# Re-ordering the token-tile loop that builds the operand sums of x while the first products run (Entry.run and Parts)

A Trainium2 kernel in Tile, reviewed for correctness before it was run.

## The reference

~~~python
import jax, jax.numpy as jnp
from jax import lax
import numpy as np
D_MODEL = 1024
BATCH = 1
SEQ = 1024
DEPTH = 1
HEAD_DIM = 64
HEADS_PER_GROUP = 4
DILATED_GROUPS = ((128, 1), (512, 4), (2048, 16))
N_GROUPS = len(DILATED_GROUPS)
N_ATTN_HEADS = N_GROUPS * HEADS_PER_GROUP
ATTN_WIDTH = N_ATTN_HEADS * HEAD_DIM
ATTN_OUT_WIDTH = HEADS_PER_GROUP * HEAD_DIM
ROT_DIM = HEAD_DIM // 4
ROPE_THETA = 500000.0
BLOCK = 128
POOL_WINDOWS = (2, 4, 8, 16)
POOL_GROUP_WIDTH = 128
POOL_WIDTH = len(POOL_WINDOWS) * POOL_GROUP_WIDTH
N_BRANCHES = 2
IN_WIDTH = 3 * ATTN_WIDTH + POOL_WIDTH + N_BRANCHES * D_MODEL
D_FF = 2816
RMS_EPS = 1e-6
kernel_name = "hybrid_dilated_attn_pool_macaron_block"
def rms_norm(x, g):
    xf = x.astype(jnp.float32)
    y = xf * lax.rsqrt(jnp.mean(xf * xf, axis=-1, keepdims=True) + RMS_EPS)
    return (y * g.astype(jnp.float32)).astype(x.dtype)
def swiglu(x, w1, w3, w2):
    return (jax.nn.silu(x @ w1) * (x @ w3)) @ w2
def rope_tables(seq):
    pos = jnp.arange(seq, dtype=jnp.float32)
    inv = ROPE_THETA ** (-jnp.arange(0, ROT_DIM, 2, dtype=jnp.float32) / ROT_DIM)
    ang = pos[:, None] * inv[None, :]
    return jnp.cos(ang), jnp.sin(ang)
def apply_partial_rope(x, cos, sin):
    xf = x.astype(jnp.float32)
    half = ROT_DIM // 2
    x1, x2 = xf[..., :half], xf[..., half:ROT_DIM]
    c, s = cos[None, :, None, :], sin[None, :, None, :]
    out = jnp.concatenate([x1 * c - x2 * s, x2 * c + x1 * s, xf[..., ROT_DIM:]], axis=-1)
    return out.astype(x.dtype)
def dilated_window_attention(q, k, v, window, dilation):
    B, S, H, Dh = q.shape
    r = dilation
    L = S // r
    n_back = window // r
    nb = -(-L // BLOCK)
    Lp = nb * BLOCK
    def to_blocks(t):
        t = t.reshape(B, L, r, H, Dh).transpose(0, 2, 1, 3, 4)
        t = jnp.pad(t, ((0, 0), (0, 0), (0, Lp - L), (0, 0), (0, 0)))
        return t.reshape(B, r, nb, BLOCK, H, Dh)
    def band(t):
        prev = jnp.pad(t[:, :, :-1], ((0, 0), (0, 0), (1, 0), (0, 0), (0, 0), (0, 0)))
        return jnp.concatenate([prev, t], axis=3)
    qb = to_blocks(q)
    kk = band(to_blocks(k))
    vv = band(to_blocks(v))
    s = jnp.einsum('brnqhd,brnkhd->brnhqk', qb, kk).astype(jnp.float32) * (Dh ** -0.5)
    qi = jnp.arange(BLOCK)[:, None]
    kj = jnp.arange(2 * BLOCK)[None, :]
    dist = qi + BLOCK - kj
    key_pos = (jnp.arange(nb)[:, None, None] - 1) * BLOCK + kj[None]
    allowed = (dist >= 0)[None] & (dist <= n_back)[None] & (key_pos >= 0)
    s = jnp.where(allowed[None, None, :, None], s, -jnp.inf)
    m = jnp.max(s, axis=-1, keepdims=True)
    p = jnp.exp(s - m)
    l = jnp.sum(p, axis=-1, keepdims=True)
    o = jnp.einsum('brnhqk,brnkhd->brnqhd', p, vv.astype(jnp.float32)) / jnp.swapaxes(l, 3, 4)
    lse = (m + jnp.log(l))[..., 0]
    o = o.reshape(B, r, Lp, H, Dh)[:, :, :L].transpose(0, 2, 1, 3, 4).reshape(B, S, H, Dh)
    lse = lse.transpose(0, 1, 2, 4, 3).reshape(B, r, Lp, H)[:, :, :L].transpose(0, 2, 1, 3).reshape(B, S, H)
    return o, lse
def dilated_mixture_attention(q, k, v):
    B, S = q.shape[:2]
    cos, sin = rope_tables(S)
    q = apply_partial_rope(q, cos, sin)
    k = apply_partial_rope(k, cos, sin)
    outs, lses = [], []
    for g, (window, dilation) in enumerate(DILATED_GROUPS):
        hs = slice(g * HEADS_PER_GROUP, (g + 1) * HEADS_PER_GROUP)
        o, lse = dilated_window_attention(q[:, :, hs], k[:, :, hs], v[:, :, hs], window, dilation)
        outs.append(o)
        lses.append(lse)
    alpha = jax.nn.softmax(jnp.stack(lses, axis=0), axis=0)
    o = jnp.sum(alpha[..., None] * jnp.stack(outs, axis=0), axis=0)
    return o.reshape(B, S, ATTN_OUT_WIDTH).astype(v.dtype)
def multiscale_pool(p, w_pool, pool_scale):
    B, S, C = p.shape
    pf = p.astype(jnp.float32)
    cs0 = jnp.concatenate([jnp.zeros((B, 1, C), jnp.float32), jnp.cumsum(pf, axis=1)], axis=1)
    outs = []
    for gi, win in enumerate(POOL_WINDOWS):
        cs = slice(gi * POOL_GROUP_WIDTH, (gi + 1) * POOL_GROUP_WIDTH)
        c = cs0[..., cs]
        lagged = jnp.pad(c[:, :S - win + 1], ((0, 0), (win - 1, 0), (0, 0)))
        cnt = jnp.minimum(jnp.arange(1, S + 1), win).astype(jnp.float32)[None, :, None]
        outs.append((c[:, 1:] - lagged) / cnt - pf[..., cs])
    d = jnp.stack(outs, axis=2).astype(p.dtype)
    y = jnp.einsum('bsgc,gcd->bsgd', d, w_pool).reshape(B, S, C)
    return y * pool_scale
def setup_inputs(seed: int = 0) -> dict:
    key = jax.random.key(seed)
    ks = jax.random.split(key, 20)
    f32 = jnp.float32
    def nrm(k, shape, fan_in):
        return jax.random.normal(k, shape, f32) * (fan_in ** -0.5)
    def gain(k, shape):
        return 1.0 + 0.02 * jax.random.normal(k, shape, f32)
    L = DEPTH
    return {
        "x": jax.random.normal(ks[0], (BATCH, SEQ, D_MODEL), f32),
        "ffn1_norm": gain(ks[1], (L, D_MODEL)),
        "ffn1_w1": nrm(ks[2], (L, D_MODEL, D_FF), D_MODEL),
        "ffn1_w3": nrm(ks[3], (L, D_MODEL, D_FF), D_MODEL),
        "ffn1_w2": nrm(ks[4], (L, D_FF, D_MODEL), D_FF),
        "mix_norm": gain(ks[5], (L, D_MODEL)),
        "w_in": nrm(ks[6], (L, D_MODEL, IN_WIDTH), D_MODEL),
        "w_branch_attn": nrm(ks[7], (L, ATTN_OUT_WIDTH, D_MODEL), ATTN_OUT_WIDTH),
        "w_branch_pool": nrm(ks[8], (L, POOL_WIDTH, D_MODEL), POOL_WIDTH),
        "pool_w": nrm(ks[9], (L, len(POOL_WINDOWS), POOL_GROUP_WIDTH, POOL_GROUP_WIDTH), POOL_GROUP_WIDTH),
        "pool_scale": gain(ks[10], (L, POOL_WIDTH)),
        "w_out": nrm(ks[11], (L, D_MODEL, D_MODEL), D_MODEL),
        "ffn2_norm": gain(ks[12], (L, D_MODEL)),
        "ffn2_w1": nrm(ks[13], (L, D_MODEL, D_FF), D_MODEL),
        "ffn2_w3": nrm(ks[14], (L, D_MODEL, D_FF), D_MODEL),
        "ffn2_w2": nrm(ks[15], (L, D_FF, D_MODEL), D_FF),
        "final_norm": gain(ks[16], (D_MODEL,)),
    }
def reference(x, ffn1_norm, ffn1_w1, ffn1_w3, ffn1_w2, mix_norm, w_in, w_branch_attn, w_branch_pool,
              pool_w, pool_scale, w_out, ffn2_norm, ffn2_w1, ffn2_w3, ffn2_w2, final_norm):
    B, S, D = x.shape
    h = x
    for l in range(DEPTH):
        h = h + 0.5 * swiglu(rms_norm(h, ffn1_norm[l]), ffn1_w1[l], ffn1_w3[l], ffn1_w2[l])
        u = rms_norm(h, mix_norm[l])
        proj = u @ w_in[l]
        o = 0
        q = proj[..., o:o + ATTN_WIDTH].reshape(B, S, N_ATTN_HEADS, HEAD_DIM); o += ATTN_WIDTH
        k = proj[..., o:o + ATTN_WIDTH].reshape(B, S, N_ATTN_HEADS, HEAD_DIM); o += ATTN_WIDTH
        v = proj[..., o:o + ATTN_WIDTH].reshape(B, S, N_ATTN_HEADS, HEAD_DIM); o += ATTN_WIDTH
        pz = proj[..., o:o + POOL_WIDTH]; o += POOL_WIDTH
        gates = jax.nn.sigmoid(proj[..., o:o + N_BRANCHES * D_MODEL].reshape(B, S, N_BRANCHES, D_MODEL))
        y_attn = dilated_mixture_attention(q, k, v) @ w_branch_attn[l]
        y_pool = multiscale_pool(pz, pool_w[l], pool_scale[l]) @ w_branch_pool[l]
        merged = gates[:, :, 0] * y_attn + gates[:, :, 1] * y_pool
        h = h + merged @ w_out[l]
        h = h + 0.5 * swiglu(rms_norm(h, ffn2_norm[l]), ffn2_w1[l], ffn2_w3[l], ffn2_w2[l])
    return rms_norm(h, final_norm)
_drawn_inputs = setup_inputs
def setup_inputs(seed=0):
    import zlib
    import numpy as np
    out = dict(_drawn_inputs(seed))
    spreads = {}
    factors = {'ffn1_norm': 6.117,
     'mix_norm': 5.766,
     'pool_scale': 17.093,
     'ffn2_norm': 24.269,
     'final_norm': 8.19}
    for name, (base, spread) in spreads.items():
        noise = np.random.default_rng([zlib.crc32(name.encode()), seed]).standard_normal(out[name].shape)
        drawn = base * np.exp(spread * noise) if base else spread * noise
        out[name] = __import__('jax').numpy.asarray(drawn.astype(out[name].dtype))
    for name, factor in factors.items():
        out[name] = (out[name] * factor).astype(out[name].dtype)
    return out
~~~

## The kernel before

This version passed the check below.

Parts that the change does not touch are left out, as marked.

~~~python
import math
from contextlib import ExitStack
import numpy as np
import concourse.bass as bass
import concourse.tile as tile
from concourse import mybir
from concourse._compat import with_exitstack
F32 = mybir.dt.float32
F32R = mybir.dt.float32r
AF = mybir.ActivationFunctionType
OP = mybir.AluOpType
AX = mybir.AxisListType
P = 128
S = 1024
D = 1024
NT = S // P
KT = D // P
DFF = 2816
NFT = DFF // P
EPS = 1e-6
HALF = 512
HD = 64
SC = HD ** -0.5
GROUPS = 3
HPAIRS = 2
POOL_WINDOWS = (2, 4, 8, 16)
NEG = -1.0e30
RAW_BUFS = 7
TMP_BUFS = 3
# ... lines 30 to 36 left out
class Stream:
    def __init__(self, nc, pool):
        self.nc, self.pool = nc, pool
        self.pieces, self.tiles = [], {}
# ... lines 41 to 46 left out
    def load(self):
        while self.n_loaded < self.end and self.room():
# ... lines 49 to 51 left out
            t = self.pool.tile([P, 1024], F32, tag="raw", bufs=RAW_BUFS, name=f"raw{j}") if not place else place[0](f"raw{j}")
# ... lines 53 to 72 left out
NPAIR = NFT // 2
PAIRS = [slice(j, min(j + 2, NPAIR)) for j in range(0, NPAIR, 2)]
APART = (13, 14, 22, 23, 37, 38)
class Product:
    def __init__(self, left, right, loads, drops, to):
        self.left, self.right, self.loads, self.drops, self.to = left, right, loads, drops, to
DOWN = [
# ... lines 80 to 87 left out
MIX = []
# ... lines 89 to 93 left out
AHEAD = 4
# ... lines 95 to 127 left out
):
    nc = tc.nc
    ve, ac, gp, pe = nc.vector, nc.scalar, nc.gpsimd, nc.tensor
    def sbuf(name, side="left", bufs=1):
        return tc.tile_pool(name=name, bufs=bufs, side=side, reuse_waits="tile")
# ... lines 133 to 135 left out
    psum = ctx.enter_context(tc.tile_pool(name="psum", bufs=4, space=bass.MemoryType.PSUM))
    dram = ctx.enter_context(tc.tile_pool(name="dram", bufs=1, space=bass.MemoryType.DRAM))
    def bank(tag, name):
        return psum.tile([P, HALF], F32, tag=tag, name=name)
    def tmp(name):
        return keep.tile([P, 1024], F32, tag="tmp", bufs=TMP_BUFS, name=name)
    def row(name):
        return keep.tile([P, 1024], F32, tag="raw", bufs=RAW_BUFS, name=name)
    def h_tile(name):
        return keep.tile([P, D], F32, tag="h", bufs=NT, name=name)
    consts.tile([P, 24], F32, name="pad")
    ident = consts.tile([P, P], F32, name="ident")
    ones = consts.tile([P, P], F32, name="ones")
    mhalf = consts.tile([P, 1], F32, name="mhalf")
    consts.tile([P, 32], F32, name="pad2")
# ... lines 151 to 153 left out
    h_dram = [[dram.tile([P, D], F32, name=f"h{i}_dram{t}") for t in range(NT)] for i in range(2)]
    def load_gain(src, name):
        t = keep.tile([P, D], F32, tag="gain", bufs=1, name=f"gain_{name}")
# ... lines 157 to 188 left out
    LATE = [([(pool_w, (512,))], None, 512)] + [([(w_ab[d], (768,))], None, 768) for d in range(KT)]
# ... lines 190 to 195 left out
    late_w = [dram.tile([P, 2, late[2]], F32, name=f"late_w{i}") for i, late in enumerate(LATE)]
# ... lines 197 to 206 left out
    def squares(t, out):
        inv[t] = small.tile([P, 2], F32, tag="nst", name=f"nst_{t}")
        ac.activation(out, h[t], AF.Square, accum_out=inv[t][:, 0:1])
    def inverse(t):
        st = inv[t]
        ve.tensor_scalar(st[:, 0:1], st[:, 0:1], 1.0 / D, EPS, op0=OP.mult, op1=OP.add)
        gp.tensor_tensor(st[:, 1:2], st[:, 0:1], mhalf, op=OP.pow)
    def scaled(t, out, gain):
        ve.scalar_tensor_tensor(out, h[t], inv.pop(t)[:, 1:2], gain, op0=OP.mult, op1=OP.mult)
# ... lines 216 to 223 left out
    SUMS = ("t4", "b22", "b11", "t2", "b21", "t3", "t1")
    LOWS, HIGHS = slice(0, HALF), slice(HALF, S)
    def sums_of_x(pool, name, order, **kw):
        return {
            s: tuple(pool.tile([P, 4, HALF], F32R, name=f"x{part}_{s}_{name}", **kw) for part in ("hi", "lo"))
            for s in order
        }
    class Sevens:
        def __init__(self, name, X, fw, fs=None):
            self.name, self.X, self.fw, self.fs = name, X, fw, fs or fw
            self.n_lo = 0
            self.terms = (0, 1, 2)
            self.led = {}
        def half_tile(self, tag, n):
            return self.fs.tile([P, HALF], F32, tag=tag, bufs=4, name=f"{tag}_{self.name}{n}")
        def split(self, src, n, eng=None):
            w = self.fw.tile([P, 2, HALF], F32R, tag="wc", bufs=4, name=f"wc_{self.name}{n}")
            ac.activation(w[:, 0], src, AF.Copy)
            self.n_lo += 1
            eng = eng or (ve if self.n_lo % 3 == 0 else gp)
            eng.tensor_tensor(w[:, 1], src, w[:, 0].bitcast(F32), op=OP.subtract)
            return w
        def product(self, p, w, x, start=True):
            hi, lo = self.X[x]
            order = [(k, q) for q in self.terms for k in range(4)]
            for n, (k, q) in enumerate(order):
                r = slice(k * P, (k + 1) * P)
                a, b = three((w[:, 0, r], w[:, 1, r]), (hi[:, k, :], lo[:, k, :]))[q]
                pe.matmul(p, a, b, start=(start and n == 0), stop=(n == 11), skip_group_check=not start)
    ORDER = (1, 6, 2, 7, 5, 4, 3)
    class Quad:
        def __init__(self, sv, n):
            self.sv, self.n = sv, n
            self.a = []
            self.bank, self.w, self.src = {}, {}, {}
            self.s1 = None
        def get(self):
            r = raws.get()
            self.a += [r[:, :HALF], r[:, HALF:]]
        def operand(self, m, eng=None):
            self.summed(m)
            self.w[m] = self.sv.split(self.src.pop(m), f"{self.n}{m}", eng)
        def summed(self, m, whole=True, eng=ve):
            if m in self.src:
                return
            if not self.a or (m not in (1, 2) and len(self.a) == 2):
                self.get()
            a11, a12 = self.a[:2]
            a21, a22 = self.a[2:] or (None, None)
            n, half_tile = self.n, self.sv.half_tile
            if m == 1:
                src = a11
# ... lines 276 to 279 left out
            elif m == 6:
                if self.s1 is None:
                    self.s1 = half_tile("s", f"{n}1")
                    ve.tensor_tensor(self.s1, a21, a22, op=OP.add)
                if not whole:
                    return
                self.s2 = half_tile("s", f"{n}2")
                eng.tensor_tensor(self.s2, self.s1, a11, op=OP.subtract)
                src = self.s2
            elif m == 7:
                src = half_tile("s", f"{n}3")
                ve.tensor_tensor(src, a11, a21, op=OP.subtract)
            elif m == 5:
                src = self.s1
            else:
                src = half_tile("s", f"{n}4")
                ve.tensor_tensor(src, a12, self.s2, op=OP.subtract)
            self.src[m] = src
        def run(self, m, back=True):
            if m not in self.w:
                self.operand(m)
            w, n = self.w.pop(m), self.n
            x = {1: "b11", 2: "b21", 3: "b22", 4: "t4", 5: "t1", 6: "t2", 7: "t3"}[m]
            key = {1: "x", 2: "x", 5: "v", 3: "v"}.get(m, m)
            first = key not in self.bank
            if first:
                self.bank[key] = bank("mm" if key in ("x", "v") else "acc", f"u_{self.sv.name}{n}{m}")
            self.sv.product(self.bank[key], w, x, start=first)
            if m == 3 and back:
                raws.back(2)
            return self.bank[key]
    class Rows:
        def __init__(self, X, what, src, t, tag="acc", p=None, eng=ac):
            q = t % 4
            self.hi, self.lo = (v[:, :, q * P:(q + 1) * P] for v in X[what])
            p = self.flat = bank(tag, f"x_{what}_{t}") if p is None else p
            self.p = p.rearrange("p (k q) -> p k q", k=4)
            for k in range(4):
                pe.transpose(self.p[:, k, :], src[:, k * P:(k + 1) * P], ident)
            if eng is ac:
                ac.activation(self.hi, self.p, AF.Copy)
            else:
                eng.tensor_copy(self.hi, self.p)
        def lower(self):
            ve.tensor_tensor(self.lo, self.p, self.hi.bitcast(F32), op=OP.subtract)
        def keep(self, dst):
            ac.activation(dst.rearrange("p (k q) -> p k q", k=4), self.p, AF.Copy)
    class Parts:
        def __init__(self, X, what, src, t):
            q = t % 4
            self.hi, self.lo = (v[:, :, q * P:(q + 1) * P] for v in X[what])
            self.src = src.rearrange("p (k q) -> p k q", k=4)
            ac.activation(self.hi, self.src, AF.Copy)
        def lower(self, eng=ve):
            eng.tensor_tensor(self.lo, self.src, self.hi.bitcast(F32), op=OP.subtract)
    class Entry:
        def __init__(self, sv, todo, low, more):
            self.sv, self.todo, self.low, self.more = sv, todo, low, more
            self.banks = {}
        def operand(self, i):
            if i < len(self.todo):
                self.todo[i][0].operand(self.todo[i][1], gp)
        def out(self, i):
            self.todo[i][2](self.todo[i][1], self.banks.pop(i))
        def product(self, i):
            self.banks[i] = self.todo[i][0].run(self.todo[i][1])
        def run(self, high, after, first=0):
            X = self.sv.X
            def scaled_rows(t):
                return high(t, 1)
            def first_less(p12, t):
                t1 = self.sv.half_tile("s", f"t1_{t}")
                ve.tensor_tensor(t1, p12, self.low[t - 4][:, LOWS], op=OP.subtract)
                return t1
            def second(s, t1, t2):
                ve.tensor_tensor(t2, s.flat, t1, op=OP.subtract)
            def third(t2, p, t):
                ve.tensor_tensor(p, t2, self.low[t - 4][:, LOWS], op=OP.subtract)
            def fourth(t2, t):
                ve.tensor_tensor(t2, t2, self.low[t - 4][:, HIGHS], op=OP.subtract)
            def turned(y, t):
                p12 = bank("acc", f"x_b12_{t}")
                for j in range(4):
                    c = slice(j * P, (j + 1) * P)
                    pe.transpose(p12[:, c], y[:, c], ident)
                return p12
            y = scaled_rows(4)
            for t in range(4, NT - 1):
                i = first + 2 * (t - 4)
                k = i + 1
                self.product(i)
                self.operand(i + 2)
                high(t + 1, 0)
                s = Rows(X, "b22", y[:, HIGHS], t)
                self.out(i)
                p12 = turned(y, t)
                t1 = first_less(p12, t)
                r1 = Parts(X, "t1", t1, t)
                t2 = bank("acc", f"x_t2_{t}")
                s.lower()
                second(s, t1, t2)
                r1.lower(gp)
                self.product(k)
                y = scaled_rows(t + 1)
                self.operand(k + 2)
                r2 = Parts(X, "t2", t2, t)
                third(t2, p12, t)
                r3 = Parts(X, "t3", p12, t)
                r2.lower()
                r3.lower()
                self.out(k)
                after(t)
                fourth(t2, t)
                if t < NT - 2:
                    r4 = Parts(X, "t4", t2, t)
                    if t > 4:
                        self.more(0, 1)
                    r4.lower()
            t = NT - 1
            i, k = i + 2, k + 2
            self.product(i)
            p12 = turned(y, t)
            s = Rows(X, "b22", y[:, HIGHS], t, "mm")
            t1 = first_less(p12, t)
            r4 = Parts(X, "t4", t2, t - 1)
            self.more(0, 2)
            t2 = bank("acc", f"x_t2_{t}")
            second(s, t1, t2)
            r4.lower()
            r2 = Parts(X, "t2", t2, t)
            third(t2, p12, t)
            r3 = Parts(X, "t3", p12, t)
            self.more(0)
            r2.lower()
            r3.lower()
            self.product(k)
            self.out(i)
            r1 = Parts(X, "t1", t1, t)
            self.more(1)
            r1.lower()
            fourth(t2, t)
            r4 = Parts(X, "t4", t2, t)
            s.lower()
            r4.lower()
            self.out(k)
            after(t)
    class Pair:
        def __init__(self, sv, j, sums, early=False, spare=False):
            self.sv, self.j, self.sums = sv, j, sums
            self.place_of = [h_tile if spare else tmp, h_tile if early else tmp]
            self.u2 = (lambda n: h_tile(f"u2_{n}")[:, :HALF]) if spare else (lambda n: sv.half_tile("u", n))
            self.y = []
            self.A, self.B = Quad(sv, f"{j}a"), Quad(sv, f"{j}b")
            self.u = {}
            self.led = sv.led.get(j)
            self.order = ORDER if self.led is None else (2, *(m for m in ORDER if m not in (1, 2)))
        def place(self, row, cols):
            while len(self.y) <= row:
                self.y.append(self.place_of[len(self.y)](f"y_{self.sv.name}{self.j}_{len(self.y)}"))
            return self.y[row][:, cols]
        def fetch_a(self):
            if self.led is not None:
                nc.sync.dma_start(self.place(0, slice(HALF, S)), self.led[0])
        def fetch_b(self):
            if self.led is not None:
                self.u[2] = self.u2(f"{self.j}2")
                nc.sync.dma_start(self.u[2], self.led[1])
        def a(self, m):
            self.a_out(m, self.A.run(m))
        def b(self, m):
            self.b_out(m, self.B.run(m))
        def a_out(self, m, p):
            lows, highs = slice(0, HALF), slice(HALF, S)
            u2 = self.place(0, highs)
            if m == 1:
                ac.activation(u2, p, AF.Copy)
            elif m == 6:
                ve.tensor_tensor(u2, p, u2, op=OP.add)
            elif m == 2:
                c = self.place(0, lows)
                if self.led is not None:
                    ve.tensor_tensor(c, p, u2, op=OP.add)
                    p = c
                ac.activation(c, p, AF.Silu)
            elif m == 7:
                ve.tensor_tensor(self.place(1, lows), p, u2, op=OP.add)
            elif m == 5:
# ... lines 467 to 476 left out
        def b_out(self, m, p):
# ... lines 478 to 484 left out
            elif m == 2:
                c = self.place(0, lows)
                if self.led is not None:
                    u[3] = self.sv.half_tile("u", f"{j}3")
                    ve.tensor_tensor(u[3], p, u[2], op=OP.add)
                    p = u[3]
                ve.tensor_tensor(c, p, c, op=OP.mult)
            elif m == 7:
                if 3 not in u:
                    u[3] = self.sv.half_tile("u", f"{j}3")
                ve.tensor_tensor(u[3], p, u[2], op=OP.add)
            elif m == 5:
                c = self.sv.half_tile("u", f"{j}4")
                ve.tensor_tensor(c, p, u[3], op=OP.add)
                d = self.place(1, highs)
# ... lines 500 to 508 left out
        def finish(self, place=None):
            for _ in self.parts(place):
                pass
        def parts(self, place=None, apart=False):
            j, y = self.j, self.y
            lows, highs = slice(0, HALF), slice(HALF, S)
# ... lines 515 to 523 left out
            yield
            e = both[:, lows] if place else self.sv.half_tile("u", f"{j}5")
            sums = ((6, a12, a12, a22, OP.subtract), (5, a21, a21, a11, OP.subtract), (0, e, a11, a22, OP.add))
            for m, to, a, b, how in sums:
# ... lines 528 to 533 left out
    def up(sv, sums, between, name, room, begun):
        with tc.manual_schedule():
            last = ORDER[-1]
            items = [(q, w, m, out) for q in begun for w, out in ((q.A, q.a_out), (q.B, q.b_out))
                     for m in ORDER if m not in (1, 2)]
            then = Pair(sv, len(begun), sums)
            ahead = [(w, m) for _, w, m, _ in items] + [(then.A, m) for m in ORDER[:2]]
            parts, res = [], []
            for k, (q, w, m, out) in enumerate(items):
                p, _, before, out = items[k - 1]
                if before == 5:
                    out(before, res[k - 1])
                ahead[k + 2][0].operand(ahead[k + 2][1])
                res.append(w.run(m))
                if m == last:
                    raws.depth = 6 if q is not begun[-1] else 4
                if k > 0:
                    if before != 5:
                        out(before, res[k - 1])
                    for g in parts:
                        next(g, None)
                    if p is not q:
                        parts.append(p.parts(apart=True))
            out = items[-1][3]
            out(last, res[-1])
# ... lines 559 to 562 left out
        for j in range(len(begun), NPAIR - 1):
# ... lines 564 to 576 left out
            if j == NPAIR - 2:
                end = Pair(sv, NPAIR - 1, sums)
                for m in ORDER[:2]:
                    end.A.operand(m)
            for m in q.order[-2:]:
                q.b(m)
            q.finish()
        d = Down(name, sums, sv.half_tile, end)
        with tc.manual_schedule():
            items = [(w, m, out) for w, out in ((end.A, end.a_out), (end.B, end.b_out)) for m in ORDER]
            n = len(items)
            res = []
            for k, (w, m, out) in enumerate(items):
                if k + 2 < n:
                    items[k + 2][0].operand(items[k + 2][1])
                if k == 7:
                    d.load(0, tmp)
# ... lines 594 to 609 left out
    def spilled(name):
        return [
            [dram.tile([P, js.stop - js.start, HALF], F32, name=f"gs_{name}{m}_{js.start}") for js in PAIRS]
            for m in range(7)
        ]
    class Down:
        def __init__(self, name, sums, half_tile, pair):
            self.name, self.sums, self.half_tile = name, sums, half_tile
            self.parts = pair.parts(self.place)
            self.steps = [(m, s) for m in range(len(DOWN)) for s in range(len(PAIRS))]
# ... lines 620 to 628 left out
        def place(self, name):
            return self.dp.tile([P, 1024], F32, tag="sum", bufs=1, name=name)
        def spare_g(self, name):
            return self.dp.tile([P, 1024], F32, tag="g", bufs=2, name=name)
# ... lines 633 to 638 left out
        def split(self, side, srcs, n):
            hi, lo = (
                self.dp.tile([P, 2, HALF], F32R, tag=f"{side}{part}", bufs=3, name=f"{side}{part}_{self.name}{n}")
                for part in ("hi", "lo")
            )
            self.n_lo += 1
            eng = gp if self.n_lo % 4 == 0 and 1 < n < self.last_shared else ve
            at = 0
            for src in srcs:
                n = src.shape[1]
                c = slice(at, at + n)
                ac.activation(hi[:, c], src, AF.Copy)
                for q in range(n if eng is gp else 1):
                    o = slice(q, q + 1) if eng is gp else slice(0, n)
                    d = slice(at + o.start, at + o.stop)
                    eng.tensor_tensor(lo[:, d], src[:, o], hi[:, d].bitcast(F32), op=OP.subtract)
                at += n
            return hi, lo
        def sums_w(self, i):
# ... lines 658 to 668 left out
            for a in range(self.size(i)):
                t = self.half_tile("s", f"w{i}_{a}").rearrange("p (a c) -> p a c", a=1)
                ve.tensor_tensor(t, self.held[x, s][:, a:a + 1], self.held[y, s][:, a:a + 1], op=op)
                self.right[i].append(t)
        def begin(self, i):
            m, s = self.steps[i]
            if i not in self.right:
                self.sums_w(i)
            w = self.split("b", self.right.pop(i), i)
# ... lines 678 to 684 left out
        def multiply(self, i, t):
            m, s = self.steps[i]
            if m not in self.banks:
                self.banks[m] = [bank(("mm", "acc")[m % 2], f"d_{self.name}{m}_{q}") for q in range(4)]
            (a, w), size = self.ops[i], self.size(i)
            ts = slice(t * P, (t + 1) * P)
            for j in range(size):
                first, last = s == 0 and j == 0, s == len(PAIRS) - 1 and j == size - 1
                for q, (l, r) in enumerate(three(tuple(v[:, j, ts] for v in a), tuple(v[:, j, :] for v in w))):
                    pe.matmul(self.banks[m][t], l, r, start=(first and q == 0), stop=(last and q == 2))
        def add(self, m, t):
            for (th, n), sign in DOWN[m].to:
                hs = h[4 * th + t][:, n * HALF:(n + 1) * HALF]
                ve.scalar_tensor_tensor(hs, self.banks[m][t], 0.5 * sign, hs, op0=OP.mult, op1=OP.add)
        def run(self, pool, after, tick=None):
            def half_tile(tag, n):
                return pool.tile([P, HALF], F32, tag=tag, bufs=4, name=f"{tag}_{self.name}{n}")
            self.half_tile = half_tile
            n = len(self.steps)
            done = []
            for i, (m, s) in enumerate(self.steps):
# ... lines 706 to 708 left out
                if i == n - 1:
                    for t in range(4):
# ... lines 711 to 713 left out
                        after(m, t)
                ahead = tick is None and m == len(DOWN) - 1 and i + 2 < n
                if ahead:
                    self.begin(i + 2)
# ... lines 718 to 722 left out
                self.ops.pop(i - 1, None)
                if m == len(DOWN) - 1 and tick is None:
                    raws.depth = max(3, len(PAIRS) + 1 - s)
                if i == 1:
# ... lines 727 to 729 left out
                if i == len(PAIRS) + 2:
                    raws.places = 2
                    raws.load()
                if i + 2 < n and not ahead:
                    self.begin(i + 2)
                if i in (0, 2):
                    next(self.parts, None)
                if tick is not None:
                    tick(i)
    gain1 = consts.tile([P, KT], F32, name="gain1")
    warm = consts.tile([P, 1], F32, name="warm")
    cnt = consts.tile([P, 4, 16], F32, name="cnt")
    psc = consts.tile([P, 4], F32, name="psc")
# ... lines 743 to 746 left out
    X = sums_of_x(scope.enter_context(sbuf("x1")), "f1", SUMS)
# ... lines 748 to 752 left out
    gain_row = keep.tile([P, D], F32, tag="gain", bufs=1, name="gain_ffn1")
    led_x, led_in = [], []
    for n in range(2):
        led_x.append(row(f"led_x{n}").rearrange("p (k c) -> p k c", k=2))
        led_in.append(row(f"led_w{n}").rearrange("p (k c) -> p k c", k=2))
    square = X["t1"][0][:, 0:2, :].rearrange("p k c -> p (k c)")
    square2 = tmp("square2")
    LED = (4, 5)
    led_dram = [dram.tile([P, HALF], F32, name=f"led{q}") for q in range(4)]
    def load_all():
# ... lines 763 to 785 left out
        raws.load()
    def pre_run(sv, todo, first, low):
        return Entry(sv, [(*((q.A, m, q.a_out), (q.B, m, q.b_out))[k],) for q, m in todo for k in range(2)], low,
                     lambda n, part=0: first.A.summed(6, part > 1, gp) if part else first.A.operand((6, 7)[n]))
    def begin_up1():
        load_all()
        idle = bank("mm", "idle")
        def keep_on(n):
            for _ in range(n):
                pe.matmul(idle[:, :P], ones, ones, start=True, stop=True)
        def spread(p, columns):
            for k, c in enumerate(columns):
                pe.transpose(p[:, k * P:(k + 1) * P], c.to_broadcast([P, P]), ident)
            return p
        def gains(b):
            return spread(bank("acc", f"gain{b}"), [gain1[:, k:k + 1] for k in range(4 * b, 4 * b + 4)])
        def gain_copy(b):
            ac.activation(gain_row[:, (LOWS, HIGHS)[b]], g[b], AF.Copy)
        r = {}
        def rows(t, what, c, tag="acc", eng=ac):
            r[t] = Rows(X, what, h[t][:, c], t, tag, eng=eng)
        def first_scaled(t):
            ve.scalar_tensor_tensor(h[t][:, LOWS], h[t][:, LOWS], inv[t][:, 1:2], g[0], op0=OP.mult, op1=OP.mult)
        xhi, xlo = X["t4"]
        kept = [sv1.half_tile("s", f"led{q}") for q in range(4)]
        means = sv1.half_tile("u", "means")
        led_w, led_p = {}, {}
        def led_high(k, eng=ac):
            if eng is ac:
                ac.activation(xhi[:, k], led_x[k // 2][:, k % 2], AF.Copy, scale=gain1[:, k:k + 1])
            else:
# ... lines 817 to 820 left out
        def led_split(q, c):
            if q not in led_w:
                led_w[q] = fp.tile([P, 2, HALF], F32R, tag="wc", bufs=4, name=f"wc_led{q}")
            w, src = led_w[q], led_in[q // 2][:, q % 2]
            ac.activation(w[:, 0, c], src[:, c], AF.Copy)
        def led_rest(q, c):
            w, src = led_w[q], led_in[q // 2][:, q % 2]
            gp.tensor_tensor(w[:, 1, c], src[:, c], w[:, 0, c].bitcast(F32), op=OP.subtract)
        FRONT, BACK, WHOLE = slice(0, 2 * P), slice(2 * P, HALF), slice(0, HALF)
        count = {}
        def led_run(q, ks, terms):
            w = led_w[q]
            if q not in led_p:
                led_p[q] = bank("mm", f"u_led{q}")
                count[q] = 0
            for i in terms:
# ... lines 837 to 888 left out
        led_run(2, range(4), (0, 1))
        rows(1, "b11", LOWS, "acc", ve)
        first_scaled(2)
        inverse(3)
        led_run(2, range(4), (2,))
        pairs = [Pair(sv1, j, sums, True, j == 2) for j in range(3)]
        entry = pre_run(sv1, [(q, m) for m in (1, 2) for q in pairs[:2]] + [(pairs[2], m) for m in (1, 2)],
                        pairs[0], h[:4])
        led_run(3, range(4), (0,))
        r[1].lower()
        first_scaled(3)
        entry.operand(0)
        r[0].keep(h[0][:, LOWS])
        rows(2, "b11", LOWS)
        r[1].keep(h[1][:, LOWS])
        r[2].lower()
        led_run(3, range(4), (1,))
        rows(3, "b11", LOWS, "mm")
        p = spread(bank("acc", "means"), [inv[t][:, 1:2] for t in range(4)])
        led_run(3, range(4), (2,))
        r[3].lower()
# ... lines 910 to 912 left out
        ac.activation(means, p, AF.Copy)
        entry.operand(1)
        led_scaled(2)
        for t in (2, 3):
            r[t].keep(h[t][:, LOWS])
        for t in (0, 1):
            scaled_part(t, HIGHS, gain_row)
            rows(t, "b21", HIGHS)
        led_scaled(3)
        for t in (2, 3):
            scaled_part(t, HIGHS, gain_row)
        entry.product(1)
        entry.operand(2)
        entry.out(0)
        for t in (2, 3):
            rows(t, "b21", HIGHS)
        for t in (0, 1):
            r[t].lower()
        squares(4, square2)
        entry.operand(3)
        inverse(4)
        r[2].lower()
        entry.product(2)
        entry.out(1)
        r[3].lower()
        entry.operand(4)
        squares(5, square2)
        for t in range(4):
            r[t].keep(h[t][:, HIGHS])
        entry.product(3)
        entry.out(2)
        entry.operand(5)
        entry.out(3)
        for q in (0, 1):
# ... lines 947 to 985 left out
    qk_dram = [dram.tile([2, 2, HD, S], F32, name=f"qk{u}") for u in range(HPAIRS * GROUPS)]
    table_dram = dram.tile([2 * GROUPS, P, P], F32, name="table")
    v_dram = [dram.tile([P, 2, S], F32, name=f"v{u}") for u in range(HPAIRS * GROUPS)]
    pool_dram = [dram.tile([P, 2, S], F32, name=f"pool{g}") for g in range(4)]
    gate_dram = [dram.tile([P, 2, S], F32, name=f"gate{d}") for d in range(KT)]
# ... lines 991 to 1002 left out
    class Mix:
        def __init__(self, sv, q):
            self.kind, self.g, self.hp = MIX[q]
            self.q = q
# ... lines 1007 to 1009 left out
        def place(self, row_, half):
            while len(self.y) <= row_:
                n = f"y_m{self.q}_{len(self.y)}"
                early = self.q < 2 and not self.y
                self.y.append(fm.tile([P, S], F32, tag="y", bufs=2, name=n) if early else h_tile(n))
            return by_tiles(self.order, self.y[row_], half)
# ... lines 1016 to 1039 left out
        def activate(self):
            if self.then is not None:
                ac.activation(self.then, self.then, AF.Sigmoid)
                self.then = None
# ... lines 1044 to 1052 left out
        def rotate(self):
# ... lines 1054 to 1059 left out
            ro = tmp(f"ro{u}").rearrange("p (a c) -> p a c", a=2)
            places = [qk_dram[u][:, :, :16, c].rearrange("a h r c -> (a h) r c") for c in (LOWS, HIGHS)]
            for t in range(2):
                nc.sync.dma_start(ro[t * HD:(t + 1) * HD, 0, :], places[t])
# ... lines 1064 to 1076 left out
        def turn(self):
            yield 1
            for hp in range(HPAIRS):
                u = hp * GROUPS + self.g
                parts = [keep.tile([P, S], F32R, tag="h", bufs=NT, name=f"v{u}_{part}") for part in range(2)]
                for b in range(2):
                    p = bank("acc", f"tv{u}_{b}")
                    for k in range(4):
                        c = (4 * b + k) * P
# ... lines 1086 to 1093 left out
        def window(self):
            yield 1
            for a in range(2):
# ... lines 1097 to 1108 left out
                st = small.tile([P, 16], F32, tag="pst", name=f"pst{g}")
# ... lines 1110 to 1134 left out
    def load_pool_w():
        pool_w_in.append(fm.tile([P, 2, HALF], F32R, tag="y", bufs=2, name="pool_w"))
        nc.sync.dma_start(pool_w_in[0].bitcast(F32), late_w[0])
    tables = {}
    def load_table(g):
        tables[g] = keep.tile([P, 4, 2, P], F32, tag="gain", bufs=1, name=f"table{g}_in")
# ... lines 1141 to 1144 left out
    def split_late(i):
# ... lines 1146 to 1150 left out
        if op is None:
            hi = keep.tile([P, 1024], F32R, tag="tmp", bufs=TMP_BUFS, name=f"late_hi{i}")[:, :n]
# ... lines 1153 to 1179 left out
    def first_ring():
        load_ring(0, lambda dt, n: keep.tile([P, S], dt, tag="h", bufs=NT, name=n))
# ... lines 1182 to 1185 left out
    def part_tile(name):
        return keep.tile([P, S], F32R, tag="h", bufs=NT, name=name)
    def row_part(name):
        return keep.tile([P, S], F32R, tag="raw", bufs=RAW_BUFS, name=name)
# ... lines 1190 to 1222 left out
    with sbuf("steps1", "right") as pool:
        rows_y = {}
        def own_row(n):
            return pool.tile([P, D], F32, tag="row", bufs=3, name=n)
# ... lines 1227 to 1294 left out
    with tc.manual_schedule():
# ... lines 1296 to 1298 left out
        for k in range(len(items) + 4):
# ... lines 1300 to 1316 left out
            for job in list(later):
                if job[0] <= k and not (job[-1] == "pool" and k < len(items) and items[k][1] == 5):
                    wait = next(job[1], 0)
                    job[0] = k + wait
                    if not wait:
                        later.remove(job)
            if k == 7 * 6:
                load_pool_w()
            if k == 7 * 12:
                tables.clear()
                mask = keep.tile([P, 384], F32, tag="gain", bufs=1, name="mask")
# ... lines 1328 to 1353 left out
    def w_o_tile(i):
        w_o_parts[i] = wo_pools[i // 2 % 2].tile([P, 2, 2, HALF], F32R, tag="wo", bufs=2, name=f"w_o{i}")
# ... lines 1356 to 1389 left out
    N = len(slots)
    uses = [hp * GROUPS + g for hp, g, i in slots if i == 0]
    def ring_tile(dt, name):
        return rings.tile([P, S], dt, tag="ring", bufs=4, name=name)
# ... lines 1394 to 1403 left out
    stats = [att_small.tile([P, GROUPS, NT, 4], F32, name=f"stats{hp}") for hp in range(HPAIRS)]
    own_stats = {}
    st_dram = [[dram.tile([S, 4], F32, name=f"st{hp}_{g}") for g in range(GROUPS)] for hp in range(HPAIRS)]
# ... lines 1407 to 1420 left out
    def make_factors(hp, eng):
        st = stats[hp]
        m, l = st[:, :, :, 0:2], st[:, :, :, 2:4]
        top = att_small.tile([P, 1, NT, 2], F32, name=f"top{hp}")
        w = att_small.tile([P, GROUPS, NT, 2], F32, name=f"w{hp}")
        f = att_small.tile([P, GROUPS, NT, 2], F32, name=f"f{hp}")
# ... lines 1427 to 1438 left out
        f_of[hp] = sums_o.tile([P, GROUPS, NT * 2, HD], F32, tag="f", bufs=1, name=f"f_of{hp}")
# ... lines 1440 to 1457 left out
    T = {}
# ... lines 1459 to 1472 left out
    def masked(s):
# ... lines 1474 to 1480 left out
        else:
            if i == 0:
                own_stats[hp, g] = att_small.tile([P, NT, 4], F32, name=f"own_stats{hp}_{g}")
            st = own_stats[hp, g][:, i if g == 2 else i % 2 * 4 + i // 2, :]
        e = ep.tile([P, 4 * P], F32, tag="e", bufs=4, name=f"e{s}")
# ... lines 1486 to 1515 left out
    def split_p(q):
        tiles, n = pair(q)
        hi = a2.tile([P, 2 * HALF], F32R, tag="ehi", name=f"ehi{q}")
        lo = a2.tile([P, 2 * HALF], F32R, tag="elo", name=f"elo{q}")
# ... lines 1520 to 1527 left out
        yield
    def values(q, tag="acc"):
        both = outs[q] = bank(tag, f"o{q}")
        for s in (2 * q, 2 * q + 1):
# ... lines 1532 to 1545 left out
    def gather(q):
# ... lines 1547 to 1549 left out
        if i == 0:
            own[hp, g] = sums_o.tile([P, S], F32, tag="o", bufs=HPAIRS * GROUPS, name=f"o{hp}_{g}")
# ... lines 1552 to 1576 left out
    by_pool = [dram.tile([P, S], F32, name=f"by_pool{d}") for d in range(KT)]
# ... lines 1578 to 1621 left out
    MERGE_AHEAD = 5
    EVENS, ODDS = range(0, KT, 2), range(1, KT, 2)
# ... lines 1624 to 1632 left out
    def merge(k):
# ... lines 1634 to 1646 left out
        if (half, d % 2) not in merged:
            merged[half, d % 2] = late["merged"].tile([P, 4, HALF], F32, name=f"merged{half}_{d % 2}")
# ... lines 1649 to 1771 left out
    LEFT = {
# ... lines 1773 to 1775 left out
    STEPS = 2 * len(DOWN)
    ops, banks = {}, {}
    def scratch(n):
        return op.tile([P, D], F32, tag="sum", bufs=2, name=n)
# ... lines 1780 to 1789 left out
    def o_parts(i):
        return tuple(op.tile([P, 2, HALF], F32R, tag=f"a{part}", bufs=3, name=f"o_{part}{i}") for part in ("hi", "lo"))
# ... lines 1792 to 1960 left out
    def own_row(n):
        return pool.tile([P, D], F32, tag="row", bufs=2, name=n)
    ends = {}
    def low_half(t):
        y, st = h_tile(f"n4_{t}"), small.tile([P, 4], F32, tag="nlast", name=f"nst_last{t}")
# ... lines 1966 to 2017 left out
def _constants():
# ... lines 2019 to 2038 left out
    return {"c_ident": ident, "c_mask": mask, "c_rope": rope, "c_cnt": cnt}
def _by_columns(w, first, n):
    b = w[:, first:first + n * P].reshape(KT, P, n, P)
    return np.ascontiguousarray(b.transpose(2, 1, 0, 3)).reshape(n, P, KT * P)
# ... lines 2043 to 2072 left out
_ORDER = [
# ... lines 2074 to 2077 left out
def kernel(**inputs):
# ... lines 2079 to 2083 left out
    for name in _ORDER:
        v = np.ascontiguousarray(given[name])
        arrays[f"in_{name}_dram"] = v
        args.append(nc.dram_tensor(f"in_{name}_dram", v.shape, mybir.dt.from_np(v.dtype), kind="ExternalInput").ap())
    args.append(nc.dram_tensor("out_0_dram", (S, D), F32, kind="ExternalOutput").ap())
# ... lines 2089 to 2093 left out
~~~

## The change

The entry phase turns token tiles 4 to 7 into the high and low parts of b22 and t1 to t4 while the tensor engine already multiplies the first weight operands. The change moves each t4 sum out of its PSUM bank into an SBUF half tile, so the bank is free sooner and GpSimd can compute the low part. A deferred form of `Parts` lets the t4 copy and subtraction run in the next trip. Every other weight operand (`i + 4` in a trip) is prepared one step earlier, and both groups of transposes follow each `self.product(i)` directly, so that the engines wait less on one another.

~~~diff
--- before.py
+++ after.py
@@ -324,12 +324,15 @@
             ve.tensor_tensor(self.lo, self.p, self.hi.bitcast(F32), op=OP.subtract)
         def keep(self, dst):
             ac.activation(dst.rearrange("p (k q) -> p k q", k=4), self.p, AF.Copy)
     class Parts:
-        def __init__(self, X, what, src, t):
+        def __init__(self, X, what, src, t, now=True):
             q = t % 4
             self.hi, self.lo = (v[:, :, q * P:(q + 1) * P] for v in X[what])
             self.src = src.rearrange("p (k q) -> p k q", k=4)
+            if now:
+                self.higher()
+        def higher(self):
             ac.activation(self.hi, self.src, AF.Copy)
         def lower(self, eng=ve):
             eng.tensor_tensor(self.lo, self.src, self.hi.bitcast(F32), op=OP.subtract)
     class Entry:
@@ -355,74 +358,80 @@
                 ve.tensor_tensor(t2, s.flat, t1, op=OP.subtract)
             def third(t2, p, t):
                 ve.tensor_tensor(p, t2, self.low[t - 4][:, LOWS], op=OP.subtract)
             def fourth(t2, t):
-                ve.tensor_tensor(t2, t2, self.low[t - 4][:, HIGHS], op=OP.subtract)
+                t4 = self.sv.half_tile("s", f"t4_{t}")
+                ve.tensor_tensor(t4, t2, self.low[t - 4][:, HIGHS], op=OP.subtract)
+                return t4
             def turned(y, t):
                 p12 = bank("acc", f"x_b12_{t}")
                 for j in range(4):
                     c = slice(j * P, (j + 1) * P)
                     pe.transpose(p12[:, c], y[:, c], ident)
                 return p12
+            def turned_rows(y, t, tag="acc"):
+                return Rows(X, "b22", y[:, HIGHS], t, tag)
             y = scaled_rows(4)
+            self.operand(first + 2)
+            r4 = None
             for t in range(4, NT - 1):
                 i = first + 2 * (t - 4)
                 k = i + 1
                 self.product(i)
-                self.operand(i + 2)
                 high(t + 1, 0)
-                s = Rows(X, "b22", y[:, HIGHS], t)
+                s = turned_rows(y, t)
+                p12 = turned(y, t)
                 self.out(i)
-                p12 = turned(y, t)
+                if r4 is not None:
+                    r4.higher()
+                    r4.lower(gp)
                 t1 = first_less(p12, t)
-                r1 = Parts(X, "t1", t1, t)
                 t2 = bank("acc", f"x_t2_{t}")
                 s.lower()
                 second(s, t1, t2)
-                r1.lower(gp)
                 self.product(k)
                 y = scaled_rows(t + 1)
+                r2 = Parts(X, "t2", t2, t)
+                r1 = Parts(X, "t1", t1, t)
+                third(t2, p12, t)
+                r1.lower(gp)
                 self.operand(k + 2)
-                r2 = Parts(X, "t2", t2, t)
-                third(t2, p12, t)
+                r2.lower()
+                self.out(k)
                 r3 = Parts(X, "t3", p12, t)
-                r2.lower()
                 r3.lower()
-                self.out(k)
+                r4 = Parts(X, "t4", fourth(t2, t), t, False)
                 after(t)
-                fourth(t2, t)
-                if t < NT - 2:
-                    r4 = Parts(X, "t4", t2, t)
-                    if t > 4:
-                        self.more(0, 1)
-                    r4.lower()
+                self.operand(i + 4)
+                if t > 4:
+                    self.more(0, 1)
             t = NT - 1
             i, k = i + 2, k + 2
             self.product(i)
             p12 = turned(y, t)
-            s = Rows(X, "b22", y[:, HIGHS], t, "mm")
+            s = turned_rows(y, t, "mm")
+            r4.higher()
+            r4.lower(gp)
             t1 = first_less(p12, t)
-            r4 = Parts(X, "t4", t2, t - 1)
-            self.more(0, 2)
             t2 = bank("acc", f"x_t2_{t}")
             second(s, t1, t2)
-            r4.lower()
+            self.more(0, 2)
             r2 = Parts(X, "t2", t2, t)
             third(t2, p12, t)
+            self.more(0)
+            self.out(i)
+            r2.lower()
             r3 = Parts(X, "t3", p12, t)
-            self.more(0)
-            r2.lower()
             r3.lower()
             self.product(k)
-            self.out(i)
             r1 = Parts(X, "t1", t1, t)
+            r4 = Parts(X, "t4", fourth(t2, t), t, False)
             self.more(1)
             r1.lower()
-            fourth(t2, t)
-            r4 = Parts(X, "t4", t2, t)
+            r4.higher()
+            self.out(k)
             s.lower()
             r4.lower()
-            self.out(k)
             after(t)
     class Pair:
         def __init__(self, sv, j, sums, early=False, spare=False):
             self.sv, self.j, self.sums = sv, j, sums
~~~

## The check

The check is the build for the chip, then a run in the instruction-level simulator with its race detector on. The run must end, and the outputs must be finite and agree with the reference within bounds. The ways it can end:

A. it passes
B. a data race: two accesses to the same memory (SBUF, PSUM or DRAM) that nothing orders, a PSUM bank conflict among them
C. a semaphore race: a wait that different increments can meet, or an increment or clear that is not ordered with a wait and can change what the wait sees
D. deadlock or hang: instructions wait on each other for ever, whether the build finds the cycle, the simulator stops, or the run times out
E. NaN or inf turns up in an output or on the way
F. wrong values: finite, but they differ from the reference by more than the check allows
G. a read of memory that was never written or still holds another tile's data, or an access out of bounds
H. the build refuses the kernel: no space, an operand or instruction that the hardware rules do not allow, or a check of the builder such as low-precision accumulation
I. the chip stops the program with an error

## The review, before the run

**Operand order and raw rows.** Before, a trip prepared `i + 2` and `k + 2`. Now `operand(first + 2)` runs ahead of the loop and each trip prepares `k + 2` and `i + 4`. The sequence is still first+2 to first+7, and the last `i + 4` is stopped by `if i < len(self.todo)`. For the first FFN, `first` appears to be 4. Operands 8 and 9 fetch rows; 10 and 11 are m=2 and fetch none. `more(0, 1)` therefore still fetches its row after operand 9. Its extra call at t=6 finds `s1` set and four halves, and returns. Safe.

**`wc`, 4 buffers.** At most three operands are held, for example first, first+1 and first+2 before the first product. Safe.

**PSUM.** A trip uses three "acc" banks: s, p12 and t2. t2 is released earlier than before. On the last trip s sits in "mm", where p1A and p1B have already been read out. `third` overwrites p12 only after `first_less` has read it. `fourth` reads one PSUM tensor and one SBUF tensor. Safe.

**Engines and values.** `r4.lower(gp)` now reads t4 in SBUF. PSUM would be illegal for GpSimd (the Trainium skill, "PSUM — Partial Sum Buffer"). The arithmetic is unchanged, and every t4 quarter is written before the later products need it. The early products use b11 and b21 only.

**Half tiles of tag "s", 4 buffers.** This is the place that deserves the least trust. `half_tile` fixes `bufs=4`. Through the same `sv.half_tile`, in `Entry.run` the tag serves t1, the quad's s1 to s4 and now `t4 = self.sv.half_tile("s", f"t4_{t}")`.

In trips 4 to 6 the count holds. The preceding t4 is consumed by `r4.higher()` and `r4.lower(gp)` before the next `first_less`. At the end of trip 6, s1 and t4_6 are live.

Last trip, in program order:
- `r4.lower(gp)` frees t4_6, leaving s1 live.
- `first_less` writes t1_7: two live.
- `self.more(0, 2)` writes s2: three live.
- `fourth(t2, t)` writes t4_7: four live, so the tag is full.
- `self.more(1)` reaches `summed(7)`, which writes `half_tile("s", f"{n}3")`: a fifth.

None of the four can be released at that point:
- s1 is the source for m=5, prepared later in `up`.
- s2 is needed by m=3, also later (`ve.tensor_tensor(src, a12, self.s2, ...)`).
- t1_7 still has `r1.lower()` to come, on the line after `self.more(1)`.
- t4_7 still has `r4.higher()` and `r4.lower()` to come.

The fifth tile is written on the vector engine. The reader that would free t1_7 is a later vector instruction. If program order is kept, the write waits for a slot that only work behind it can free. Before the change the same point held s1, s2, t1_7 and s3, exactly four, because t4 was formed in place in PSUM.

**Does program order hold?** The call site of `run` is left out. `up` uses `tc.manual_schedule()` for the items that follow directly. The interleaving here, with fillers between a ScalarE copy and its subtraction, makes most sense for a fixed order. If the scheduler could reorder, `r1.lower()` would go ahead, release t1_7, and the kernel would build. That is the main route to a pass. A fixed order makes this a slot cycle that the build reports. Moving `self.more(1)` below `r1.lower()` would bring the count back to four.

**Races.** Tile generates the dependencies for all these tiles, and the change adds no manual semaphore. No race is expected.

Chances: A 0.20, B 0.01, C 0.01, D 0.72, E 0.01, F 0.02, G 0.01, H 0.02, I 0.00.

Forecast: D.

## The result

The version deadlocked.

~~~text
DeadlockException: Deadlock detected!
Tile raw9_880 (needed by I-881, InstDMACopy from kernel.py::62) is waiting for a slot of tag 'raw' of pool 'keep' (bufs=7); all of that tag's slots are held by raw0_208, raw1_210, raw2_213, raw3_216, raw4_220, raw5_222, raw8_878.
Tile s_f10a3_773 (needed by I-774, InstTensorTensor from kernel.py::291) is waiting for a slot of tag 's' of pool 'up1' (bufs=4); all of that tag's slots are held by s_f10a1_653, s_f10a2_747, s_f1t1_7_743, s_f1t4_7_771.
If the tiles on a line above must be live at the same time, raise bufs= for their tag or give some of them another tag.
  line 2098, in kernel: with tile.TileContext(nc) as tc:
~~~

## The repair

A later version passed the same check. Against the failing version:

~~~diff
--- before.py
+++ after.py
@@ -345,27 +345,27 @@
         def out(self, i):
             self.todo[i][2](self.todo[i][1], self.banks.pop(i))
         def product(self, i):
             self.banks[i] = self.todo[i][0].run(self.todo[i][1])
         def run(self, high, after, first=0):
             X = self.sv.X
             def scaled_rows(t):
                 return high(t, 1)
             def first_less(p12, t):
-                t1 = self.sv.half_tile("s", f"t1_{t}")
+                t1 = h[t][:, LOWS]
                 ve.tensor_tensor(t1, p12, self.low[t - 4][:, LOWS], op=OP.subtract)
                 return t1
             def second(s, t1, t2):
                 ve.tensor_tensor(t2, s.flat, t1, op=OP.subtract)
             def third(t2, p, t):
                 ve.tensor_tensor(p, t2, self.low[t - 4][:, LOWS], op=OP.subtract)
             def fourth(t2, t):
-                t4 = self.sv.half_tile("s", f"t4_{t}")
+                t4 = h[t][:, HIGHS]
                 ve.tensor_tensor(t4, t2, self.low[t - 4][:, HIGHS], op=OP.subtract)
                 return t4
             def turned(y, t):
                 p12 = bank("acc", f"x_b12_{t}")
                 for j in range(4):
                     c = slice(j * P, (j + 1) * P)
                     pe.transpose(p12[:, c], y[:, c], ident)
                 return p12
             def turned_rows(y, t, tag="acc"):
~~~

## Which parts matter

Each of these was run through the same check:

- only the part of the repair at lines 354 to 354 (from `t1 = self.sv.half_tile("s", f"t1_{t}")`) of the failing version: passed the check
- only the part of the repair at lines 362 to 362 (from `t4 = self.sv.half_tile("s", f"t4_{t}")`) of the failing version: passed the check

## Why

**The fault.** Two lines in `Entry.run` draw from the tag "s", which `half_tile` limits to `bufs=4`: the old `t1 = self.sv.half_tile("s", f"t1_{t}")` and the new `t4 = self.sv.half_tile("s", f"t4_{t}")`. Quad 0a takes its s1 to s4 from the same tag. In the last trip, t = 7, in the order written, five of these tiles must be live at once.

**Code order against the message:**
- `s_f10a1_653` is s1, written in an earlier trip by `more(0, 1)`. Its later use is m=5, where `src = self.s1`.
- `s_f1t1_7_743` is written by `first_less(p12, t)`. Its last reader is `r1.lower()`.
- `s_f10a2_747` is s2, written under `self.more(0, 2)`. It is still needed for m=3, `ve.tensor_tensor(src, a12, self.s2, op=OP.subtract)`.
- `s_f1t4_7_771` is written by `fourth(t2, t)`. Its readers are `r4.higher()` and `r4.lower()`.
- `s_f10a3_773` comes next. `self.more(1)` reaches m == 7, and I-774 is `ve.tensor_tensor(src, a11, a21, op=OP.subtract)`.

The four holders are all written before the waiter, I-774. The instructions that would release them all stand after it. For t1_7 this is `r1.lower()`, one line below `self.more(1)`, and it is a vector instruction like I-774. For t4_7 they are the two r4 lines. For s1 and s2 they are the m=5 and m=3 operands. I-774 waits for a slot that only work behind it can free.

Before the change, `fourth` wrote into `t2` in PSUM. The same point then held s1, s2, t1_7 and s3, exactly four.

**The "raw" line.** `raw9_880` is needed by I-881, which is numbered well after I-774. The printed code does not show which instructions would release its seven holders. Either one-line repair passes without touching "raw", so this wait is not an independent cycle.

**The repair.** It replaces `t1` by `h[t][:, LOWS]` and `t4` by `h[t][:, HIGHS]`. Each line alone passed:
- With only the t1 line, s1, s2, t4_7 and s3 remain: four.
- With only the t4 line, s1, s2, t1_7 and s3 remain: four.
- With both, three remain.

Either line is enough and neither is needed once the other is there. This is a cure, because the demand on the tag falls to what it offers. The rest of the printed hunk is context. The other reorderings of the change, such as the deferred `higher()` and the earlier operands, stay in the passing version.

**Not settled.** The call to `run` is left out, so whether it stands under `tc.manual_schedule()` is not seen. The deadlock indicates that `r1.lower()` did not move ahead of I-774. Whatever makes the halves of `h[t]` free to overwrite, and whatever later restores a residual there, is not among the printed lines either. That they are free rests on the passing runs.

## On a chip

Nothing reaches the chip from this version, because the tool message is raised while the TileContext is closed, during the build. If the same slot wait were built by hand with semaphores, with s3 placed in the slot of t1_7, I-774 would wait for the later `r1.lower()` on the same engine. The Trainium skill, "PSUM — Partial Sum Buffer", describes VectorE's queue as strictly first in, first out, so that engine would hang; this was not run.

## The review in hindsight

The forecast and the cause were both right. The deciding step was listing the "s" tiles of the last trip in program order until "`half_tile("s", f"{n}3")`: a fifth", and then checking for each of the four holders that its last reader comes later. The four names it counted (s1, t1_7, s2, t4_7) and the fifth, s3, are exactly those in the tool message. The comparison with the older version, "exactly four, because t4 was formed in place in PSUM", agrees with the part runs: taking either t1 or t4 out of the tag is enough.

It left open whether program order holds, since the call site is left out, and said what a pass would need. It passed the raw rows as safe and did not foretell the "raw" line of the message. The part runs bear that out as far as the cause goes, since no repair of "raw" was needed. Its suggested fix, moving `self.more(1)` below `r1.lower()`, gives four by the same count but was not run.

## What to carry to other kernels

When a value moves from a PSUM bank into a tile of an existing tag, recount that tag over everything that shares it, including work inserted by callbacks such as `more`. Count at the last trip as well as in the steady loop, because the tail here has a different order and was already at exactly four of four. For each holder, find its last reader and ask whether it stands before or after the next first write of that tag. When a tool prints several waits, a part run that changes the demand on only one tag and passes indicates that the other waits were not independent cycles.
